# A change to a kernel

A Trainium2 kernel in raw Bass. Each change is traced through the code before it is run; then its result is given, and at the end why.

## The inputs

From the reference program:

~~~python
D_MODEL = 1024
BATCH = 1
SEQ = 512
DEPTH = 2
CTX_LEN = 256
GRID_W = 64
EPS = 1e-6
D_CONV = 512
CONV_WIDTH = 31
GLA_HEADS = 4
GLA_DK = 64
GLA_DV = 128
GLA_QK = GLA_HEADS * GLA_DK
GLA_V = GLA_HEADS * GLA_DV
GLA_RANK = 16
GLA_GATE_NORM = 16.0
GLA_CHUNK = 64
ATT_HEADS = 8
ATT_KV_HEADS = 2
ATT_GROUP = ATT_HEADS // ATT_KV_HEADS
ATT_HD = 64
ATT_Q = ATT_HEADS * ATT_HD
ATT_KV = ATT_KV_HEADS * ATT_HD
ATT_BLOCK = 128
ROPE_AXIS_DIM = ATT_HD // 2
ROPE_THETA = 10000.0
IN_SPLITS = (D_CONV, D_CONV, D_CONV,
             GLA_QK, GLA_QK, GLA_V, GLA_V, GLA_RANK, GLA_RANK,
             ATT_Q, ATT_KV, ATT_KV, ATT_Q,
             D_MODEL, D_MODEL, D_MODEL)
N_IN = sum(IN_SPLITS)
D_INNER = 2 * D_MODEL
D_MLSTM = D_INNER // 2
D_RET = D_INNER - D_MLSTM
N_HEADS_MLSTM = 4
N_HEADS_RET = 4
HD_M = D_MLSTM // N_HEADS_MLSTM
HD_R = D_RET // N_HEADS_RET
CONV_K = 4
CHUNK = 64
ROPE_BASE = 10000.0
D_IN_PROJ = 5 * D_MLSTM + 2 * N_HEADS_MLSTM + 4 * D_RET
def setup_inputs(seed=0):
    out = dict(first_inputs(seed))
    for name, value in second_inputs(seed + 1).items():
        if name != "x":
            out[name + "_2"] = value
    return out
def setup_inputs(seed=0):
    import zlib
    import numpy as np
    out = dict(_drawn_inputs(seed))
    spreads = {}
    factors = {'c_ctx': 2.73,
     'norm_g': 8.0,
     'b_mod': 6.256,
     'b_in': 8.0,
     'conv_dw_b': 8.0,
     'conv_ln_g': 8.0,
     'conv_ln_b': 8.0,
     'gla_b_gate': 7.698,
     'gla_norm_g': 8.0,
     'q_norm_g': 8.0,
     'k_norm_g': 8.0,
     'norm_g_2': 6.852,
     'conv_b_2': 190.577,
     'b_igate_2': 64.0,
     'gn_m_2': 60.093,
     'gn_r_2': 38.239,
     'final_g_2': 22.253}
    for name, (base, spread) in spreads.items():
        noise = np.random.default_rng([zlib.crc32(name.encode()), seed]).standard_normal(out[name].shape)
        drawn = base * np.exp(spread * noise) if base else spread * noise
        out[name] = jnp.asarray(drawn.astype(out[name].dtype))
    for name, factor in factors.items():
        out[name] = (out[name] * factor).astype(out[name].dtype)
    return out
~~~

## The kernel

This version passes the check below. Parts that the changes do not touch are left out, as marked.

~~~python
from contextlib import ExitStack
import numpy as np
import concourse.bass as bass
from concourse import mybir
F32 = mybir.dt.float32
I32 = mybir.dt.int32
ALU = mybir.AluOpType
ACT = mybir.ActivationFunctionType
AX = mybir.AxisListType
P = 128
D = 1024
KD = D // P
TC, TX = 256, 512
T = TC + TX
DEPTH = 2
EPS = 1e-6
HALF_PI = float(np.pi / 2)
C_VAL, C_GLU, C_CGATE, C_GQ, C_GK, C_GV, C_GG, C_LR, C_AQ, C_AK, C_AV, C_AG, C_M = (
    0, 512, 1024, 1536, 1792, 2048, 2560, 3072, 3104, 3616, 3744, 3872, 4384)
TAPS, PAD = 31, 15
# ... lines 21 to 24 left out
CH = 128
NCH = TX // CH
K_ID, K_HALF, K_ONE, K_PERM, K_CAUS, K_ANTI, K_NEG, K_DEC, K_XI, K_ZETA, K_GCH, K_FREQ, K_SEL, K_END = np.cumsum(
# ... lines 28 to 73 left out
    def core(n):
        for c in range(NCH):
            yield ([("ub", n)] if c == 0 and n < 4 else []) + [("scores", n, c)]
            yield [("values", n, c)]
            yield [("turn", n, c)]
# ... lines 79 to 92 left out
        self.nc, self.ctx, self.known, self.at, self.sems = nc, ctx, known, {}, {}
# ... lines 94 to 98 left out
        assert key not in self.at, key
        self.at[key] = (name, count)
# ... lines 101 to 107 left out
        self.m, self.eng, self.who, self.name, self.n = counts, eng, who, None, {}
    def stage(self, name):
        self.name = f"{self.who}_{name}"
        self.n.setdefault(self.name, 0)
    def tell(self, key=None):
        self.n[self.name] += 1
        if key is not None:
            self.m.mark(key, self.name, self.n[self.name])
        return self.m.sem(self.name), 1
    def link(self, ins, key=None):
        ins.then_inc(*self.tell(key))
        self.eng.wait_ge(self.m.sem(self.name), self.n[self.name])
def write_program(nc, I, out, known):
    with ExitStack() as ctx:
# ... lines 122 to 124 left out
        at = m.reached
        const = sb("const", [P, K_END])
        xT = sb("xT", [P, KD, T])
        hT = sb("hT", [P, KD, T])
        RING, SLOT = 4, 2048
        wring = sb("wring", [P, RING, SLOT])
        NSET = 7
# ... lines 132 to 139 left out
        small = sb("small", [P, 96])
        A0, A1, A2 = 12 * T, 13312, 3328
        arena = sb("arena", [P, A0 + A1 + A2])
# ... lines 143 to 150 left out
        res, _ = cut(0, 12, T)
        gq, o = cut(A0, 2, T)
        gk, o = cut(o, 2, T)
        gv, o = cut(o, 6, 512)
        lr, o = cut(o, T)
        bA, o = cut(o, T)
        bC, o = cut(o, T)
        bE, o = cut(o, T)
        bQ, o = cut(o, T)
        bK, o = cut(o, T)
        bS, o = cut(o, T)
        kst, o = cut(o, 6, P)
        ST, o = cut(o, 2, 256)
# ... lines 164 to 169 stand in the diff
        av, o = cut(o, 6, P)
# ... lines 171 to 176 left out
        UW = TC + TX + 4 * PAD
        up, o = cut(A0 + A1, 4, UW)
        UO = {"c": 0, "x": TC + 2 * PAD}
        cg, _ = cut(A0 + A1, 4, T)
        mT, o = cut(A0, KD, T)
        mg, o = cut(o, 6, T)
        my, o = cut(o, 6, T)
        assert o <= A0 + A1 + A2, o
        xin, _ = cut(A0, 6, D)
        rows, _ = cut(0, NSET, P)
        xout, _ = cut(0, 4, D)
# ... lines 188 to 211 left out
        ps = ctx.enter_context(nc.psum_tensor("ps", [P, 8, 512], F32))
        bank = [ps[:, i, :] for i in range(8)]
        NARROW, WIDE = {"A": [0, 1], "V": [2, 3]}, {"A": [0, 1, 4, 5], "V": [2, 3, 6, 7]}
        GLA_RINGS = {"A": [0, 1, 7], "V": [2, 3]}
        CELL = {"A": [0, 1, 4], "V": [2, 3, 5]}
        turn_of, last_on, bank_of = {"A": 0, "V": 0}, {}, {}
        ident = const[:, K_ID:K_ID + P]
        ones = const[:, K_ONE:K_ONE + P]
# ... lines 220 to 222 left out
        SEG = {"x": (TC, TX), "c": (0, TC)}
        def segs(l):
            return ["x", "c"] if l < DEPTH - 1 else ["x"]
# ... lines 226 to 236 left out
        N_G, B_MOD, B_IN, B_AQ, B_AG, B_M, CW_B, LN_G, LN_B, G_B, G_N, B_AK, QN, KN, B_LR = (
# ... lines 238 to 245 left out
        def _(eng):
            pe = Lane(m, eng, "pe")
            pe.stage("start")
            rings = [WIDE]
            def claim(*banks):
# ... lines 251 to 264 stand in the diff
                plan.append([parts(slot) if parts else [(slot, view)], None])
                landed[n % RING] += 16 * len(plan[n][0])
                eng.wait_ge(m.sem(f"w_slot{n % RING}"), landed[n % RING])
                return wring[:, n % RING, 0:K * C].rearrange("p (k c) -> p k c", c=C)
            def used(key):
                plan[-1][1] = key
            def wv(t, c0, C):
                return t[:, c0:c0 + C].rearrange("(k p) c -> p k c", p=P)
            def acc(parts):
                def mms(out):
                    for i, (o_, a, b_) in enumerate(parts):
                        last = eng.matmul(o_(out), a, b_, start=(i == 0), stop=(i == len(parts) - 1))
                    return last
                return mms
            def project(key, w, c, src, K, sg, ring="A", M=P):
# ... lines 280 to 293 stand in the diff
                for g, u0, nu in (("x", 2, 4), ("c", 0, 2)):
                    def mms(o_, k=k, u0=u0, nu=nu):
                        for u in range(nu):
                            last = eng.transpose(o_[:, u * P:(u + 1) * P], xin[:, u0 + u, k * P:(k + 1) * P], ident)
                        return last
                    job("A", ("xT", k, g), mms)
# ... lines 300 to 326 stand in the diff
                    claim(4, 5, 6)
                for half in range(2):
                    def mms(o_, half=half):
                        for u in range(3):
                            last = eng.transpose(o_[:, u * P:(u + 1) * P],
                                                 bS[:, (half * 3 + u) * P:(half * 3 + u + 1) * P], ident)
                        return last
                    eng.wait_ge(*at(("gla ks", key)))
                    job("A", ("kst", key, half), mms)
                order = [0, 1, 2, 3, 4, 5] if d == 0 else [1, 0, 5, 4, 3, 2]
                steps = [2 * u + c for u in order for c in ((0, 1) if d == 0 else (1, 0))]
# ... lines 338 to 343 stand in the diff
                        eng.wait_ge(*at(("gla ki", key)))
                        job("V", ("att", key, u), acc_two(key, slice(u * P, u * P + P)))
                att(order[0])
                for ui, u in enumerate(order):
                    sg = "c" if u < 2 else "x"
                    outs = sg in segs(l)
                    col0 = u * P if u < 2 else (u - 2) * P
                    att(order[ui + 1] if ui < 5 else None)
                    if outs:
                        eng.wait_ge(*at(("att masked", key, u)))
                        eng.wait_ge(*at(("gla v", l)))
# ... lines 355 to 361 left out
                        last.then_inc(*pe.tell(("att used", key, u)))
                    for c in ((0, 1) if d == 0 else (1, 0)):
                        ch = 2 * u + c
                        si = steps.index(ch)
                        if outs and si > 0:
                            eng.wait_ge(*at(("state", key, si)))
# ... lines 368 to 374 left out
                        if outs:
                            if si == 0:
                                m.mark(("state used", key, si), *m.at[("att used", key, u)])
                            else:
                                last.then_inc(*pe.tell(("state used", key, si)))
                        if si < 11:
                            eng.wait_ge(*at(("kst", key, 1)))
                            eng.wait_ge(*at(("gla v", l)))
                            job("V", ("con", key, si),
                                lambda o_: eng.matmul(o_[:, 0:256], kst[c * 64:c * 64 + 64, u, :],
                                                      gv[c * 64:c * 64 + 64, u, p * 256:p * 256 + 256],
# ... lines 386 to 392 stand in the diff
                        last = eng.matmul(o_[:, hh * P:(hh + 1) * P], bK[:, tk], bQz[hh][:, tk], start=True, stop=True)
                    return last
                return mms
            def gla_gate(l, p, d):
                pe.stage("gla_gate")
                for sg in ("x", "c"):
                    t0, n = SEG[sg]
                    eng.wait_ge(*at(("gup", l)))
                    eng.wait_ge(*at(("lr", l, "c", 1)))
                    job("A", ("z", (l, p, d), sg),
                        lambda o_: eng.matmul(o_[:, 0:n], gup[32 * d:32 * d + RANK, p * P:(p + 1) * P],
                                              lr[32 * d:32 * d + RANK, t0:t0 + n], start=True, stop=True))
            def gla_out_norm(l, p):
                pe.stage("gla_norm")
                for hh in range(2):
                    for sg in segs(l):
                        t0, n = SEG[sg]
                        eng.wait_ge(*at(("gla sq", l, 2 * p + hh)))
# ... lines 411 to 439 left out
                        def mms(o_, half=half):
                            for u in range(nb):
                                kt = half * nb + u
                                last = eng.transpose(o_[:, u * P:(u + 1) * P], pr[:, i % 3, kt * P:(kt + 1) * P], ident)
                            return last
# ... lines 445 to 449 left out
                    def mms(o_):
                        for kt in range(nkt):
                            last = eng.matmul(o_[r0:r0 + 64, 0:nq * P], av[:, kt, g * 64:(g + 1) * 64],
                                              pt[:, hn % 2, kt, 0:nq * P], start=(kt == 0), stop=(kt == nkt - 1))
                        return last
# ... lines 455 to 472 left out
            for l in range(DEPTH):
# ... lines 474 to 482 left out
                both = ["x", "c"]
                wi = I["w_in"][l]
                w = weights(wv(wi, C_LR, 32), KD, 32)
                for sg in both:
                    for d in range(2):
# ... lines 488 to 490 left out
                        job("A", ("lr", l, sg, d), acc([(lambda o_: o_[32 * d:32 * d + RANK, 0:n],
                                                         w[:, k, d * RANK:(d + 1) * RANK], hT[:, k, t0:t0 + n])
                                                        for k in range(KD)]))
# ... lines 494 to 499 stand in the diff
                    eng.wait_ge(*at("vrow in"))
                    for g0 in range(0, width, 256):
                        cw = min(256, width - g0)
                        w = weights(wv(wi, c0 + g0, cw), KD, cw)
                        for u in range(6):
# ... lines 505 to 547 stand in the diff
                        eng.wait_ge(*at(("hsq", l, name, j)))
                        job("A", ("hss", l, name, j, sg),
                            lambda o_: eng.matmul(o_[:, 0:n], const[:, K_HALF:K_HALF + P], sq[:, t0:t0 + n],
                                                  start=True, stop=True))
                    src = ak[:, j, TC:T] if name == "k" else res[:, 8 + j, TC:T]
                    eng.wait_ge(*at(("normed", l, name, j)))
                    job("V", ("rot", l, name, j),
                        lambda o_: eng.matmul(o_[:, 0:TX], const[:, K_PERM:K_PERM + P], src, start=True, stop=True))
# ... lines 556 to 578 stand in the diff
                        for j in range(2):
# ... lines 580 to 582 left out
                    for b_, nm in enumerate(("w_conv_out", "w_gla_out", "w_attn_out")):
                        if a == 0:
                            eng.wait_ge(*at(("branch", l, b_)))
# ... lines 586 to 604 left out
            for l in range(DEPTH):
                L = 2 + l
# ... lines 607 to 617 left out
                    def mms(o_):
                        for c in range(NCH):
                            for q_, r_ in enumerate((rI, rM, rF, rW)):
                                o4 = (c * 4 + q_) * 4
                                last = eng.transpose(o_[:, o4:o4 + 4], r_[0:4, c * P:(c + 1) * P], ident[0:4, 0:4])
                        return last
# ... lines 624 to 668 left out
                                def mms(o_):
                                    for j in range(2):
                                        last = eng.transpose(o_[:, j * P:(j + 1) * P], q[:, 2 + j, ts], ident)
                                    return last
# ... lines 673 to 712 left out
                    def mms(o_, u=u, half=half):
                        for k in range(4):
                            last = eng.transpose(o_[:, k * P:(k + 1) * P],
                                                 hT[:, half * 4 + k, TC + u * P:TC + (u + 1) * P], ident)
                        return last
# ... lines 718 to 720 left out
        def _(eng):
            act = Lane(m, eng, "act")
            act.stage("start")
            def fn(out_, in_, func, key=None, **kw):
                act.link(eng.activation(out_, in_, func, **kw), key)
            def evac(key, out_, lo, n, func=ACT.Copy, rows_=slice(0, P), **kw):
                eng.wait_ge(*at(("full", key)))
                fn(out_, bank_of[key][rows_, lo:lo + n], func, ("free", key), **kw)
            for k in range(KD):
                for g in ("x", "c"):
                    t0, n = SEG[g]
                    evac(("xT", k, g), xT[:, k, t0:t0 + n], 0, n)
# ... lines 733 to 742 stand in the diff
                             bias=col(s, B_MOD + f))
            def head_of_layer(L):
# ... lines 745 to 750 left out
                for c_, sg in sgs if L < 4 else ():
                    t0, n = SEG[sg]
                    for k in range(KD):
# ... lines 754 to 761 stand in the diff
                        kw = {"bias": col(l, b0 + j)} if b0 is not None else {}
                        evac((name, l, j, sg), dst[:, j, t1:t1 + n], 0, n, func, **kw)
            def gate_first(l, p, d):
# ... lines 765 to 773 stand in the diff
                    t0, n = SEG[sg]
                    evac(("z", prev, sg), bA[:, t0:t0 + n], 0, n, ACT.Identity, bias=col(l, G_B + 2 * d + p))
                fn(bE, bA, ACT.Abs)
                fn(bE, bE, ACT.Exp, scale=-1.0)
                fn(bE, bE, ACT.Ln, ("gla ln", prev), bias=1.0)
            def gate_second(l, p, d):
                act.stage("gla_gate")
# ... lines 781 to 790 stand in the diff
                for half in range(2):
                    evac(("kst", key, half), kst[:, half * 3:half * 3 + 3, :], 0, 384)
                    m.mark(("kst", key, half), *m.at[("free", ("kst", key, half))])
            def out_norm(l, p):
                act.stage("gla_norm")
                for hh, buf in ((0, bA), (1, bK)):
                    eng.wait_ge(*at(("gla core", (l, p, 1))))
                    for sg in segs(l):
                        t0, n = SEG[sg]
                        src = ps[:, 4 + hh, 0:512] if sg == "x" else ps[:, 6, hh * 256:hh * 256 + 256]
                        fn(buf[:, t0:t0 + n], src, ACT.Copy)
                    m.mark(("gla o", l, 2 * p + hh), act.name, act.n[act.name])
                m.mark(("gla out read", l, p), act.name, act.n[act.name])
                for hh in range(2):
                    for sg in segs(l):
                        t0, n = SEG[sg]
                        evac(("gss", l, 2 * p + hh, sg), bE[:, t0:t0 + n], 0, n, ACT.Sqrt, scale=1.0 / P, bias=eps[:, :])
# ... lines 808 to 832 left out
            for l in range(DEPTH):
# ... lines 834 to 836 left out
                both = ["x", "c"]
                act.stage("proj1")
                for sg in both:
                    for d in range(2):
                        t0, n = SEG[sg]
                        r = slice(32 * d, 32 * d + RANK)
                        evac(("lr", l, sg, d), lr[r, t0:t0 + n], 0, n, ACT.Identity, rows_=r, bias=cols[r, l, B_LR:B_LR + 1])
# ... lines 844 to 879 stand in the diff
                        evac(("ak", l, g, sg), ak[:, g, t0:t0 + n], 0, n, ACT.Identity, bias=col(l, B_AK + g))
# ... lines 881 to 886 stand in the diff
                        evac(("hss", l, name, j, sg), rs[:, t0:t0 + n], 0, n, ACT.Sqrt, bias=eps[:, :])
# ... lines 888 to 910 stand in the diff
                    if a:
# ... lines 912 to 928 left out
            for l in range(DEPTH):
                L = 2 + l
# ... lines 931 to 1014 left out
        def _(eng):
# ... lines 1016 to 1035 left out
            def norm(L):
# ... lines 1037 to 1039 left out
                if L < 4:
                    eng.wait_ge(*at(("free", (("mod", L), 11, 1))))
# ... lines 1042 to 1044 left out
                for c_, sg in sgs:
# ... lines 1046 to 1048 left out
                    for k in range(KD):
                        g = gsT[:, k, c_:c_ + 1] if L < 4 else col(6, k)
                        stt(hT[:, k, t0:t0 + n], xT[:, k, t0:t0 + n], g, rstd[:, t0:t0 + n], M_, M_,
# ... lines 1052 to 1069 stand in the diff
                last = bC[:, 63:T:64].unsqueeze(2).broadcast_to([P, 12, 64])
# ... lines 1071 to 1090 stand in the diff
                order = [0, 1, 2, 3, 4, 5] if d == 0 else [1, 0, 5, 4, 3, 2]
# ... lines 1092 to 1097 stand in the diff
                        return
                    if ui >= 2 and ("c" if order[ui - 2] < 2 else "x") in segs(l):
                        eng.wait_ge(*at(("att used", key, order[ui - 2])))
                    k = ("att", key, u)
                    eng.wait_ge(*at(("full", k)))
                    tt(AM[:, ui % 2, :].rearrange("p (a b) -> p a b", b=P),
                       bank_of[k][:, 0:256].rearrange("p (a b) -> p a b", b=P), mask, M_, ("free", k))
                    m.mark(("att masked", key, u), *m.at[("free", k)])
                masked(0)
# ... lines 1107 to 1112 stand in the diff
                        if si == 11:
                            continue
                        k = ("con", key, si)
                        eng.wait_ge(*at(("full", k)))
                        eng.wait_ge(*at(("gla dec", key)))
                        if si >= 1:
                            eng.wait_ge(*at(("state used", key, si - 1)))
# ... lines 1120 to 1126 stand in the diff
                dve.stage("gla_norm")
                t0 = 0 if l < DEPTH - 1 else TC
                for hh, buf in ((0, bA), (1, bK)):
                    h = 2 * p + hh
                    eng.wait_ge(*at(("gla o", l, h)))
                    tt(bC[:, t0:T], buf[:, t0:T], buf[:, t0:T], M_, ("gla sq", l, h))
                    for sg in segs(l):
                        eng.wait_ge(*at(("free", ("gss", l, h, sg))))
                    rcp(bE[:, t0:T], bE[:, t0:T], ("gss read", l, h))
                    tt(buf[:, t0:T], buf[:, t0:T], bE[:, t0:T], M_)
                    stt(res[:, 4 + h, t0:T], buf[:, t0:T], col(l, G_N), res[:, 4 + h, t0:T], M_, M_,
                        ("gla out done", l, p) if hh else ("gla half done", l, p))
            att_no = [0]
            def attend(l, sg):
# ... lines 1141 to 1143 left out
                for n_ in range(n_all + 2):
# ... lines 1145 to 1158 left out
                    if n_ >= 2:
# ... lines 1160 to 1164 left out
                        if qb == 0 and hn >= 2:
                            eng.wait_ge(*at(("full", owners[hn - 2])))
                        for half in range(2 if sg == "x" else 1):
                            k = ("pT", i, half)
                            eng.wait_ge(*at(("full", k)))
# ... lines 1170 to 1178 left out
            for l in range(DEPTH):
                if l == 0:
                    dve.stage("squares")
                    eng.wait_ge(*at(("free", ("xT", KD - 1, "c"))))
                    for k in range(KD):
                        squares(0, k)
# ... lines 1185 to 1200 stand in the diff
                for j, name in ((0, "k"), (1, "k"), (0, "q"), (1, "q"), (2, "q"), (3, "q")):
                    seg = ["x", "c"] if name == "k" else segs(l)
                    t0 = 0 if "c" in seg else TC
                    src = ak[:, j, :] if name == "k" else res[:, 8 + j, :]
                    g = col(l, KN) if name == "k" else small[:, 20 + l:21 + l]
                    for sg in seg:
                        eng.wait_ge(*at(("free", ("ak", l, j, sg) if name == "k" else ("aq", l, j, sg))))
# ... lines 1208 to 1213 left out
                    eng.wait_ge(*at(("full", k)))
# ... lines 1215 to 1219 left out
                        m.mark(("q ready", l, j, "c"), *m.at[("q ready", l, j, "x")])
# ... lines 1221 to 1233 stand in the diff
                    rcp(rs[:, t0:t0 + n], rs[:, t0:t0 + n])
                for j in range(4):
                    for sg in segs(l):
                        t0, n = SEG[sg]
# ... lines 1238 to 1246 stand in the diff
                for a in range(4):
                    eng.wait_ge(*at(("free", ("mgate", l, a, 2, 1, last))))
                    for b_ in range(3):
                        eng.wait_ge(*at(("free", ("mout", l, a, b_, 1, last))))
# ... lines 1251 to 1254 left out
                for j in range(KD):
                    for sg in segs(l):
                        t0, n = SEG[sg]
                        k = ("y", l, j, sg)
                        eng.wait_ge(*at(("full", k)))
# ... lines 1260 to 1284 left out
            for l in range(DEPTH):
                L = 2 + l
# ... lines 1287 to 1289 left out
                R = slice(0, 4)
# ... lines 1291 to 1387 left out
        def _(eng):
# ... lines 1389 to 1413 left out
            for l in range(DEPTH):
                L = 2 + l
# ... lines 1416 to 1539 left out
    const, gscan, rope, _ = shape_constants()
# ... lines 1541 to 1549 left out
    nc, _ = program(program(None)[1])
    r = _run(nc, [arrays], core_ids=[0])
    return r.results[0]["out_0"]
~~~

## The check

Each version is built for the chip and then run in the instruction-level simulator with its race detector on. The run must end, and the outputs must be finite and agree with the reference within bounds. A version can fail by a data race, a semaphore race, a deadlock, NaN or inf, wrong values, a read of memory that it has not written, or a refusal by the build. The simulator fills memory that was never written with NaN and refuses most reads of bytes that still belong to an earlier tile. The race detector takes semaphore waits and drains, with what follows from them, as order. Queue order serves between TensorE's matmuls and transposes, except in the row-tile case below; on another engine it does not order a compute instruction's write after an earlier compute instruction's read, whatever the distance. It also counts as data races, when nothing orders them, two engines on one PSUM bank and 32-partition quadrant, reads included; two matmuls from different row tiles of one tiling mode into one bank and quadrant; and two Pool instructions in which different Q7 cores both read or both write the same 16 partitions, the cores being counted from each operand's start partition. A wait on an engine's compute instruction covers its earlier compute instructions. Most reads of SBUF or PSUM bytes last written under another tensor's name are refused, padding included.

## Change 1, to the kernel above

~~~diff
--- before.py
+++ after.py
@@ -164,6 +164,7 @@
         AM, o = cut(o, 2, 256)
         assert o <= A0 + A1, o
         bQz = [bQ, rstd[:, :]]
+        dec = [small[:, 0:12], small[:, 72:84]]
         gup = sb("gup", [P, 256])
         gscan = sb("gscan", [P, T])
         ak, o = cut(A0, 2, T)
@@ -251,14 +252,16 @@
                 for b in banks:
                     if b in last_on:
                         eng.wait_ge(*at(("free", last_on.pop(b))))
-            def job(ring, key, mms):
+            def next_bank(ring, key):
                 turn_of[ring] += 1
                 b = rings[0][ring][turn_of[ring] % len(rings[0][ring])]
                 if b in last_on:
                     eng.wait_ge(*at(("free", last_on[b])))
                 last_on[b] = key
                 bank_of[key] = bank[b]
-                mms(bank[b]).then_inc(*pe.tell(("full", key)))
+                return b
+            def job(ring, key, mms):
+                mms(bank[next_bank(ring, key)]).then_inc(*pe.tell(("full", key)))
             def weights(view, K, C, parts=None):
                 n = len(plan)
                 slot = wring[:, n % RING, 0:K * C].rearrange("p (k c) -> p k c", c=C)
@@ -280,14 +283,25 @@
                 t0, n = SEG[sg]
                 job(ring, key, acc([(lambda o_: o_[0:M, 0:n], w[:, k, c:c + M], src[:, k, t0:t0 + n])
                                     for k in range(K)]))
-            def tiles(name, l, wt, c0, ntile, seg, src=hT, K=KD, ring="A", width=2):
-                for j0 in range(0, ntile, width):
-                    k = min(width, ntile - j0)
-                    w = weights(wv(wt, c0 + j0 * P, k * P), K, k * P)
-                    for j in range(k):
+            def tiles_by_part(name, l, wt, c0, ntile, seg, first=0):
+                for j0 in range(first, first + ntile, 2):
+                    w = weights(wv(wt, c0 + j0 * P, 2 * P), KD, 2 * P)
+                    for j in range(2):
                         for sg in seg:
-                            project((name, l, j0 + j, sg), w, j * P, src, K, sg, ring)
-                    used(("full", (name, l, j0 + k - 1, seg[-1])))
+                            t0, n = SEG[sg]
+                            key = (name, l, j0 + j, sg)
+                            b = next_bank("A", key)
+                            for k in range(KD):
+                                mm = eng.matmul(bank[b][:, 0:n], w[:, k, j * P:(j + 1) * P], hT[:, k, t0:t0 + n],
+                                                start=(k == 0), stop=(k == KD - 1))
+                                if k == KD - 1:
+                                    mm.then_inc(*pe.tell(("full", key)))
+                                if k % 2:
+                                    yield
+                    used(("full", (name, l, j0 + 1, seg[-1])))
+            def tiles(*a):
+                for _ in tiles_by_part(*a):
+                    pass
             eng.wait_ge(*at("const in"))
             eng.wait_ge(m.sem("x_in"), 16 * 2)
             for k in range(KD):
@@ -300,27 +314,28 @@
             eng.wait_ge(*at("rows in"))
             for s in range(NSET):
                 job("A", ("cols", s), lambda o_: eng.transpose(o_[:, 0:P], rows[:, s, :], ident))
-            def modulate(L, groups=None):
-                if L < 2:
-                    modulation(("mod", L), I["w_mod"][L], 0, 2, groups)
-                else:
-                    modulation(("mod", L), I["w_ada_2"][L - 2], 16, 1, groups)
-            def modulation(key, wt, col0, ncol, groups):
+            def modulate(L, groups=range(12)):
+                for _ in mod_by_part(L, groups):
+                    pass
+            def mod_by_part(L, groups):
+                key = ("mod", L)
+                wt, col0, ncol = (I["w_mod"][L], 0, 2) if L < 2 else (I["w_ada_2"][L - 2], 16, 1)
                 eng.wait_ge(*at(("cT",)))
-                for g in (groups or range(12)):
+                for g in groups:
                     w = weights(wv(wt, g * 256, 256), KD, 256)
                     for j in range(2):
                         job("A", (key, g, j), acc([(lambda o_: o_[:, 0:ncol], w[:, k, j * P:(j + 1) * P],
                                                     cT[:, col0 + k:col0 + k + 8 * (ncol - 1) + 1:8])
                                                    for k in range(KD)]))
                     used(("full", (key, g, 1)))
+                    yield
             def square_sum(L, k):
                 for i, sg in enumerate(["x", "c"] if L < 2 else ["x"]):
                     t0, n = SEG[sg]
                     eng.wait_ge(*at(("squares", L, sg, k)))
                     mm = eng.matmul(bank[4 + i][:, 0:n], ones, hT[:, k, t0:t0 + n], start=(k == 0), stop=(k == KD - 1))
                     mm.then_inc(*pe.tell(("ss", L, sg, k)))
-            def gla_core(l, p, d):
+            def gla_core(l, p, d, between, rate):
                 pe.stage("gla_core")
                 key = (l, p, d)
                 if d == 0:
@@ -338,6 +353,9 @@
                 accs = {"x": [bank[4], bank[5]], "c": [bank[6], bank[6]]}
                 if d == 0 and (l, p) != (0, 0):
                     eng.wait_ge(*at(("gla out read", l if p else l - 1, 1 - p)))
+                if d == 0:
+                    gla_gate(l, p, 1)
+                    pe.stage("gla_core")
                 def att(u):
                     if u is not None and ("c" if u < 2 else "x") in segs(l):
                         eng.wait_ge(*at(("gla qi", key)))
@@ -386,7 +404,11 @@
                                                       start=True, stop=True))
                             if not outs:
                                 m.mark(("state used", key, si), *m.at[("full", ("con", key, si))])
+                        for _ in range(rate):
+                            next(between, None)
                 m.mark(("gla core", key), *m.at[("state used", key, 11)])
+                for _ in between:
+                    pass
             def acc_two(key, tk):
                 def mms(o_):
                     for hh in range(2):
@@ -494,6 +516,8 @@
                 used(("full", ("lr", l, "c", 1)))
                 gla_gate(l, 0, 0)
                 pe.stage("proj1")
+                tiles("val", l, wi, C_VAL, 4, segs(l))
+                tiles("glu", l, wi, C_GLU, 4, segs(l))
                 tiles("gq", l, wi, C_GQ, 2, segs(l))
                 tiles("gk", l, wi, C_GK, 2, both)
                 def value_rows(name, c0, width, row, bc):
@@ -505,43 +529,32 @@
                             job("A", (name, l, g0 // 256, u), acc(
                                 [(lambda o_: o_[:, 0:cw], hT[:, k, u * P:(u + 1) * P], w[:, k, :]) for k in range(KD)]
                                 + [(lambda o_: o_[:, 0:cw], ones[row:row + 1, :], const[row:row + 1, K_SEL + bc + g0:K_SEL + bc + g0 + cw])]))
+                            yield
                         used(("full", (name, l, g0 // 256, 5)))
-                value_rows("gv", C_GV, 512, 32 * (l + 1), 0)
-                tiles("gg", l, wi, C_GG, 4, segs(l))
-                gla_core(l, 0, 0)
-                gla_gate(l, 0, 1)
-                pe.stage("proj1")
-                tiles("val", l, wi, C_VAL, 4, segs(l))
-                gla_core(l, 0, 1)
-                pe.stage("proj1")
-                tiles("glu", l, wi, C_GLU, 4, segs(l))
+                for _ in value_rows("gv", C_GV, 512, 32 * (l + 1), 0):
+                    pass
+                def keys_values():
+                    def twice(slot):
+                        return [(slot[:, :, g * P + hf * 64:g * P + hf * 64 + 64], wv(wi, C_AK + g * 64, 64))
+                                for g in range(2) for hf in range(2)]
+                    w = weights(None, KD, 256, twice)
+                    for g in range(2):
+                        for sg in both:
+                            project(("ak", l, g, sg), w, g * P, hT, KD, sg)
+                            yield
+                    used(("full", ("ak", l, 1, "c")))
+                    yield from value_rows("av", C_AV, 128, 96, l * P)
+                gla_core(l, 0, 0, tiles_by_part("gg", l, wi, C_GG, 4, segs(l)), 2)
+                gla_core(l, 0, 1, tiles_by_part("aq", l, wi, C_AQ, 2, segs(l)), 1)
                 gla_out_norm(l, 0)
                 gla_gate(l, 1, 0)
                 pe.stage("proj1")
-                tiles("aq", l, wi, C_AQ, 4, segs(l))
-                gla_core(l, 1, 0)
-                gla_gate(l, 1, 1)
-                pe.stage("proj1")
-                gla_core(l, 1, 1)
+                tiles("aq", l, wi, C_AQ, 2, segs(l), 2)
+                gla_core(l, 1, 0, mod_by_part(l + 1, range(0, 6)), 1)
+                gla_core(l, 1, 1, keys_values(), 1)
                 gla_out_norm(l, 1)
+                modulate(l + 1, range(6, 12))
                 pe.stage("attn_proj")
-                def twice(slot):
-                    out_ = []
-                    for g in range(2):
-                        for hf in range(2):
-                            c1 = g * P + hf * 64
-                            out_.append((slot[:, :, c1:c1 + 64], wv(wi, C_AK + g * 64, 64)))
-                    return out_
-                w = weights(None, KD, 256, twice)
-                for g in range(2):
-                    for sg in both:
-                        t0, n = SEG[sg]
-                        job("A", ("ak", l, g, sg), acc(
-                            [(lambda o_: o_[:, 0:n],
-                              w[:, k, g * P:(g + 1) * P],
-                              hT[:, k, t0:t0 + n]) for k in range(KD)]))
-                used(("full", ("ak", l, 1, "c")))
-                value_rows("av", C_AV, 128, 96, l * P)
                 for j, name in ((0, "k"), (1, "k"), (0, "q"), (1, "q"), (2, "q"), (3, "q")):
                     for sg in (both if name == "k" else segs(l)):
                         t0, n = SEG[sg]
@@ -556,23 +569,25 @@
                 if l < DEPTH - 1:
                     attend(l, "c")
                 attend(l, "x")
+                pe.stage("merge")
+                rings[0] = WIDE
+                tiles("ag", l, wi, C_AG, 4, segs(l))
                 pe.stage("conv_ln")
-                rings[0] = WIDE
                 for sg in segs(l):
                     t0, n = SEG[sg]
                     eng.wait_ge(*at(("conv", l)))
                     job("A", ("csum", l, sg), acc([(lambda o_: o_[:, 0:n], ones, res[:, j, t0:t0 + n])
                                                    for j in range(4)]))
+                pe.stage("merge")
+                tiles("cgate", l, wi, C_CGATE, 2, segs(l))
+                pe.stage("conv_ln")
                 for sg in segs(l):
                     t0, n = SEG[sg]
                     eng.wait_ge(*at(("conv squares", l, sg)))
-                    job("A", ("csq", l, sg), acc([(lambda o_: o_[:, 0:n], ones, mg[:, j, t0:t0 + n])
+                    job("A", ("csq", l, sg), acc([(lambda o_: o_[:, 0:n], ones, mT[:, j, t0:t0 + n])
                                                   for j in range(4)]))
                 pe.stage("merge")
-                modulate(l + 1)
-                pe.stage("merge")
-                tiles("ag", l, wi, C_AG, 4, segs(l))
-                tiles("cgate", l, wi, C_CGATE, 4, segs(l))
+                tiles("cgate", l, wi, C_CGATE, 2, segs(l), 2)
                 for a in range(4):
                     for b_ in range(3):
                         w = weights(wv(wi, C_M + b_ * D + a * 256, 256), KD, 256)
@@ -733,10 +748,10 @@
             for s in range(NSET):
                 evac(("cols", s), cols[:, s, :], 0, P)
             fn(cT[:, :], cols[:, 6, 8:32], ACT.Silu, ("cT",))
-            def modulate(L, groups=None):
+            def modulate(L, groups=range(12)):
                 act.stage("modulation")
                 s, ncol = (L, 2) if L < 2 else (L + 2, 1)
-                for g in (groups or range(12)):
+                for g in groups:
                     for j in range(2):
                         f = 2 * g + j
                         evac((("mod", L), g, j), modT[:, L % 2, f, 0:ncol], 0, ncol, ACT.Identity,
@@ -754,8 +769,8 @@
                         eng.wait_ge(*at(("h scaled", L, sg, k)))
                         fn(hT[:, k, t0:t0 + n], hT[:, k, t0:t0 + n], ACT.Identity,
                            ("h ready", L, sg) if k == KD - 1 else None, bias=modT[:, L % 2, k, c_:c_ + 1])
-            def tiles(name, l, dst, ntile, seg, func=ACT.Identity, b0=None, off=None):
-                for j in range(ntile):
+            def tiles(name, l, dst, ntile, seg, func=ACT.Identity, b0=None, off=None, first=0):
+                for j in range(first, first + ntile):
                     for sg in seg:
                         t0, n = SEG[sg]
                         t1 = off[sg] + PAD if off else t0
@@ -765,9 +780,8 @@
                 act.stage("gla_gate")
                 prev = (l, p, d)
                 i = l * 4 + p * 2 + d
-                if i:
-                    q = i - 1
-                    eng.wait_ge(*at(("gla ks", (q // 4, q // 2 % 2, q % 2))))
+                if d:
+                    eng.wait_ge(*at(("gla ki", (l, p, 0))))
                 if d == 0 and i:
                     eng.wait_ge(*at(("gla out done", (i - 1) // 4, (i - 1) // 2 % 2)))
                 for sg in ("x", "c"):
@@ -781,10 +795,14 @@
                 key = (l, p, d)
                 eng.wait_ge(*at(("gla cum", key)))
                 fn(bE, bC, ACT.Exp, ("gla e", key), scale=1.0 / 16)
-                fn(bK, bC, ACT.Exp, ("gla ek", key), scale=-1.0 / 16)
                 fn(bS, bS, ACT.Exp, ("gla es", key), scale=1.0 / 16)
                 end = bC[:, 63:T:64] if d == 0 else bC[:, 0:T:64]
-                fn(small[:, 0:12], end, ACT.Exp, ("gla dec", key), scale=1.0 / 16)
+                fn(dec[d], end, ACT.Exp, ("gla dec", key), scale=1.0 / 16)
+            def gate_third(l, p, d):
+                act.stage("gla_gate")
+                if d:
+                    eng.wait_ge(*at(("gla core", (l, p, 0))))
+                fn(bK, bC, ACT.Exp, ("gla ek", (l, p, d)), scale=-1.0 / 16)
             def kstate(l, p, d):
                 act.stage("gla_core")
                 key = (l, p, d)
@@ -844,36 +862,44 @@
                         m.mark(("lr", l, sg, d), *m.at[("free", ("lr", l, sg, d))])
                 gate_first(l, 0, 0)
                 act.stage("proj1")
+                eng.wait_ge(*at(("up zero", l)))
+                tiles("val", l, up, 4, segs(l), b0=B_IN, off=UO)
+                tiles("glu", l, res[:, 0:4, :], 4, segs(l), ACT.Sigmoid, B_IN + 4)
+                gate_second(l, 0, 0)
+                gate_third(l, 0, 0)
+                act.stage("proj1")
                 tiles("gq", l, gq, 2, segs(l), b0=B_IN + C_GQ // P)
                 tiles("gk", l, gk, 2, both, b0=B_IN + C_GK // P)
-                gate_second(l, 0, 0)
-                act.stage("proj1")
                 for g in range(2):
                     for u in range(6):
                         evac(("gv", l, g, u), gv[:, u, g * 256:(g + 1) * 256], 0, 256)
                 m.mark(("gla v", l), *m.at[("free", ("gv", l, 1, 5))])
-                tiles("gg", l, res[:, 4:8, :], 4, segs(l), ACT.Silu, B_IN + C_GG // P)
                 kstate(l, 0, 0)
                 gate_first(l, 0, 1)
                 act.stage("proj1")
-                eng.wait_ge(*at(("up zero", l)))
-                tiles("val", l, up, 4, segs(l), b0=B_IN, off=UO)
+                tiles("gg", l, res[:, 4:8, :], 1, segs(l), ACT.Silu, B_IN + C_GG // P)
                 gate_second(l, 0, 1)
+                act.stage("proj1")
+                tiles("gg", l, res[:, 4:8, :], 3, segs(l), ACT.Silu, B_IN + C_GG // P, first=1)
+                gate_third(l, 0, 1)
                 kstate(l, 0, 1)
                 act.stage("proj1")
-                tiles("glu", l, res[:, 0:4, :], 4, segs(l), ACT.Sigmoid, B_IN + 4)
+                tiles("aq", l, res[:, 8:12, :], 2, segs(l), b0=B_AQ)
                 out_norm(l, 0)
                 gate_first(l, 1, 0)
+                gate_second(l, 1, 0)
+                gate_third(l, 1, 0)
                 act.stage("proj1")
-                tiles("aq", l, res[:, 8:12, :], 4, segs(l), b0=B_AQ)
-                gate_second(l, 1, 0)
+                tiles("aq", l, res[:, 8:12, :], 2, segs(l), b0=B_AQ, first=2)
                 kstate(l, 1, 0)
                 gate_first(l, 1, 1)
+                modulate(l + 1, range(0, 3))
                 gate_second(l, 1, 1)
+                modulate(l + 1, range(3, 6))
+                gate_third(l, 1, 1)
                 kstate(l, 1, 1)
-                out_norm(l, 1)
                 act.stage("attn_proj")
-                eng.wait_ge(*at(("gla out done", l, 1)))
+                eng.wait_ge(*at(("gla ks", (l, 1, 1))))
                 for g in range(2):
                     for sg in both:
                         t0, n = SEG[sg]
@@ -881,6 +907,9 @@
                 for u in range(6):
                     evac(("av", l, 0, u), av[:, u, :], 0, P)
                 m.mark(("av", l), *m.at[("free", ("av", l, 0, 5))])
+                out_norm(l, 1)
+                modulate(l + 1, range(6, 12))
+                act.stage("attn_proj")
                 for j, name in ((0, "k"), (1, "k"), (0, "q"), (1, "q"), (2, "q"), (3, "q")):
                     for sg in (both if name == "k" else segs(l)):
                         t0, n = SEG[sg]
@@ -888,23 +917,28 @@
                 if l < DEPTH - 1:
                     attend(l, "c")
                 attend(l, "x")
+                act.stage("merge")
+                tiles("ag", l, mg, 4, segs(l), ACT.Silu, B_AG)
                 act.stage("conv_ln")
                 for sg in segs(l):
                     t0, n = SEG[sg]
                     evac(("csum", l, sg), sq[:, t0:t0 + n], 0, n, scale=1.0 / 512)
+                act.stage("merge")
+                tiles("cgate", l, cg, 2, segs(l), ACT.Silu, B_IN + C_CGATE // P)
+                act.stage("conv_ln")
                 for sg in segs(l):
                     t0, n = SEG[sg]
                     evac(("csq", l, sg), rs[:, t0:t0 + n], 0, n, ACT.Sqrt, scale=1.0 / 512, bias=eps[:, :])
+                act.stage("merge")
+                tiles("cgate", l, cg, 2, segs(l), ACT.Silu, B_IN + C_CGATE // P, first=2)
+                act.stage("conv_ln")
                 for j in range(4):
                     for sg in segs(l):
                         t0, n = SEG[sg]
                         eng.wait_ge(*at(("conv scaled", l, j, sg)))
                         fn(res[:, j, t0:t0 + n], res[:, j, t0:t0 + n], ACT.Silu, ("conv act", l, j, sg),
                            scale=col(l, LN_G + j), bias=col(l, LN_B + j))
-                modulate(l + 1)
                 act.stage("merge")
-                tiles("ag", l, mg, 4, segs(l), ACT.Silu, B_AG)
-                tiles("cgate", l, cg, 4, segs(l), ACT.Silu, B_IN + C_CGATE // P)
                 eng.wait_ge(*at(("branch", l, 2)))
                 eng.wait_ge(*at(("branch", l, 0)))
                 for a in range(4):
@@ -1052,18 +1086,11 @@
                             ("h scaled", L, sg, k))
                 if L == 4:
                     m.mark(("h ready", 4, "x"), *m.at[("h scaled", 4, "x", KD - 1)])
-            def gate(l, p, d):
+            def gate_first(l, p, d):
                 dve.stage("gla_gate")
                 key = (l, p, d)
-                i = l * 4 + p * 2 + d
                 eng.wait_ge(*at(("gla ln", key)))
                 stt(bA, bA, 0.0, bE, ALU.min, S_)
-                if i:
-                    q = i - 1
-                    eng.wait_ge(*at(("gla core", (q // 4, q // 2 % 2, q % 2))))
-                if d == 0 and i:
-                    q = (i - 1) // 2
-                    eng.wait_ge(*at(("gla out done", q // 2, q % 2)))
                 eng.wait_ge(*at("gscan in"))
                 dve.link(eng.tensor_tensor_scan(bC, gscan[:, :], bA, 0.0, M_, A_))
                 v3 = lambda x_: x_.rearrange("p (a b) -> p a b", b=64)
@@ -1071,20 +1098,24 @@
                 if d == 0:
                     tt(v3(bS), last, v3(bC), S_, ("gla cum", key))
                 else:
-                    tt(v3(bK), last, v3(bC), S_)
+                    tt(v3(bE), last, v3(bC), S_)
+                    eng.wait_ge(*at(("full", ("kst", (l, p, 0), 1))))
                     tt(bS, bC, bA, S_)
-                    tt(bC, bK, bA, A_, ("gla cum", key))
+                    tt(bC, bE, bA, A_, ("gla cum", key))
+            def gate_second(l, p, d):
+                dve.stage("gla_gate")
+                key = (l, p, d)
                 t0 = 0 if l < DEPTH - 1 else TC
-                eng.wait_ge(*at(("gla e", key)))
-                eng.wait_ge(*at(("free", ("gq", l, 1, segs(l)[-1]))))
+                eng.wait_ge(*at(("gla es", key)))
                 eng.wait_ge(*at(("free", ("gk", l, 1, "c"))))
+                tt(bS, gk[:, p, :], bS, M_, ("gla ks", key))
+                if d:
+                    eng.wait_ge(*at(("gla core", (l, p, 0))))
                 for hh in range(2):
                     r = slice(hh * 64, hh * 64 + 64)
                     stt(bQz[hh][r, t0:T], gq[r, p, t0:T], 0.125, bE[r, t0:T], M_, M_, ("gla qi", key) if hh else None)
                 eng.wait_ge(*at(("gla ek", key)))
                 tt(bK, gk[:, p, :], bK, M_, ("gla ki", key))
-                eng.wait_ge(*at(("gla es", key)))
-                tt(bS, gk[:, p, :], bS, M_, ("gla ks", key))
             def core(l, p, d):
                 dve.stage("gla_core")
                 key = (l, p, d)
@@ -1092,6 +1123,7 @@
                 steps = [2 * u + c for u in order for c in ((0, 1) if d == 0 else (1, 0))]
                 mask = const[:, K_CAUS:K_CAUS + P] if d == 0 else const[:, K_ANTI:K_ANTI + P]
                 mask = mask.unsqueeze(1).broadcast_to([P, 2, P])
+                gate_at = 1 if d == 0 else None
                 def masked(ui):
                     u = order[ui]
                     if not ("c" if u < 2 else "x") in segs(l):
@@ -1107,6 +1139,9 @@
                 for ui, u in enumerate(order):
                     if ui < 5:
                         masked(ui + 1)
+                    if ui == gate_at:
+                        gate_first(l, p, 1)
+                        dve.stage("gla_core")
                     for c in ((0, 1) if d == 0 else (1, 0)):
                         ch = 2 * u + c
                         si = steps.index(ch)
@@ -1120,7 +1155,7 @@
                         if si == 0:
                             cp(ST[:, 1, :], bank_of[k][:, 0:256], ("free", k))
                         else:
-                            stt(ST[:, (si + 1) % 2, :], ST[:, si % 2, :], small[:, ch:ch + 1], bank_of[k][:, 0:256],
+                            stt(ST[:, (si + 1) % 2, :], ST[:, si % 2, :], dec[d][:, ch:ch + 1], bank_of[k][:, 0:256],
                                 M_, A_, ("free", k))
                         m.mark(("state", key, si + 1), *m.at[("free", k)])
             def out_norm(l, p):
@@ -1185,16 +1220,13 @@
                 norm(l)
                 dve.link(eng.memset(bQz[0][64:128, :], 0.0))
                 dve.link(eng.memset(bQz[1][0:64, :], 0.0))
-                gate(l, 0, 0)
-                core(l, 0, 0)
-                gate(l, 0, 1)
-                core(l, 0, 1)
-                out_norm(l, 0)
-                gate(l, 1, 0)
-                core(l, 1, 0)
-                gate(l, 1, 1)
-                core(l, 1, 1)
-                out_norm(l, 1)
+                for p in range(2):
+                    gate_first(l, p, 0)
+                    gate_second(l, p, 0)
+                    core(l, p, 0)
+                    gate_second(l, p, 1)
+                    core(l, p, 1)
+                    out_norm(l, p)
                 m.mark(("branch", l, 1), *m.at[("gla out done", l, 1)])
                 dve.stage("rope")
                 eng.wait_ge(*at("rope in"))
@@ -1221,13 +1253,18 @@
                 if l < DEPTH - 1:
                     attend(l, "c")
                 attend(l, "x")
+                dve.stage("merge")
+                t0 = 0 if l < DEPTH - 1 else TC
+                last = segs(l)[-1]
+                eng.wait_ge(*at(("free", ("ag", l, 3, last))))
+                tt(res[:, 8:12, t0:T], res[:, 8:12, t0:T], mg[:, 0:4, t0:T], M_, ("branch", l, 2))
                 dve.stage("conv_ln")
                 for sg in segs(l):
                     t0, n = SEG[sg]
                     eng.wait_ge(*at(("free", ("csum", l, sg))))
                     mean = sq[:, t0:t0 + n].unsqueeze(1).broadcast_to([P, 4, n])
                     tt(res[:, 0:4, t0:t0 + n], res[:, 0:4, t0:t0 + n], mean, S_)
-                    tt(mg[:, 0:4, t0:t0 + n], res[:, 0:4, t0:t0 + n], res[:, 0:4, t0:t0 + n], M_, ("conv squares", l, sg))
+                    tt(mT[:, 0:4, t0:t0 + n], res[:, 0:4, t0:t0 + n], res[:, 0:4, t0:t0 + n], M_, ("conv squares", l, sg))
                 for sg in segs(l):
                     t0, n = SEG[sg]
                     eng.wait_ge(*at(("free", ("csq", l, sg))))
@@ -1238,9 +1275,6 @@
                         tt(res[:, j, t0:t0 + n], res[:, j, t0:t0 + n], rs[:, t0:t0 + n], M_, ("conv scaled", l, j, sg))
                 dve.stage("merge")
                 t0 = 0 if l < DEPTH - 1 else TC
-                last = segs(l)[-1]
-                eng.wait_ge(*at(("free", ("ag", l, 3, last))))
-                tt(res[:, 8:12, t0:T], res[:, 8:12, t0:T], mg[:, 0:4, t0:T], M_, ("branch", l, 2))
                 eng.wait_ge(*at(("free", ("cgate", l, 3, last))))
                 eng.wait_ge(*at(("conv act", l, 3, last)))
                 tt(res[:, 0:4, t0:T], res[:, 0:4, t0:T], cg[:, :, t0:T], M_, ("branch", l, 0))
~~~

### Trace

1. The hunks in order.
 - `dec` gives two decay vectors, `small[:, 0:12]` and `small[:, 72:84]`.
 - PE: `next_bank` is split out of `job`; `tiles_by_part` and `mod_by_part` become generators; `gla_core` takes `between, rate` and issues `gla_gate(l, p, 1)` itself when d is 0.
 - PE layer order: val and glu go first; gg, aq, modulation and ak/av run inside the four cores. After attention the order is ag, csum, two cgate tiles, csq, two cgate tiles.
 - ACT: the same reorder, `gate_third` is split off, and `tiles` takes `first`.
 - DVE: `gate` is split in two; `gate_first(l, p, 1)` sits in core d=0 at `ui == 1`; squares move from `mg` to `mT`; branch 2 moves earlier.

2. Half-finished accumulations. `tiles_by_part` yields after k=1,3,5,7, so core matmuls fall between parts of one group. Could one of them clear that group's bits? Inside the steps, core jobs use ring "V" (banks 2,3) and accumulators 4,5,6; the generator holds one of `GLA_RINGS["A"]`, 0,1,7. The kst and z jobs on "A" are all issued before the first `next(between, None)`. The Trainium skill's PSUM page limits a start flag's clearing to its own 2 KiB bank, so the open group keeps its bits.

3. Ring order between PE and ACT.
 - Core (l,0,0): PE issues kst 0,1, z x,c, then gg; ACT evacuates kst, z, gg 0, then gg 1 to 3.
 - For l=0, gg has 8 jobs of 4 yields, 32; 12 steps at rate 2 take 24, and `for _ in between` drains the rest.
 - ACT stops at `gate_second(l, 0, 1)` for "gla cum". DVE gives it at ui=1 after "gla ln" and `("full", ("kst", (l, p, 0), 1))`, both available without further core steps.
 - `gate_third` waits "gla core", marked on step 11. PE may stall there on a free gg bank, but ACT evacuates all gg before `gate_third`.
 - Cores (l,0,1), (l,1,0), (l,1,1) carry aq 0-1, modulation 0-5, then ak and av (4+6 yields in 12 steps); ACT evacuates in those orders. No cycle appears.

4. `bA` and `bE` during core d=0. ACT rewrites both in `gate_first(l,p,1)`, with the "gla ks" wait gone. The replacement is "gla ki" of (l,p,0), DVE's last instruction of `gate_second`, after the `stt` that read `bE` and the `tt`s that read `bA`. For d=0, p=1, "gla out done" follows all out_norm reads.

5. `bC` and `bS` during core d=0. DVE's new scan overwrites `bC` while the core runs. ACT's last `bC` reader for d=0 is `gate_third`, "gla ek", and DVE waited for it before "gla ki". `bS` is read by PE transposes; `eng.wait_ge(*at(("full", ("kst", (l, p, 0), 1))))` precedes `tt(bS, bC, bA, S_)`. Using `bE` as scratch is also ordered, since "gla ln" means ACT has finished there.

6. Decay. DVE reads `dec[0]` through core d=0 while ACT writes `dec[1]`; the ranges are disjoint. `dec[0]` is next written after "gla out done". Whether `small[:, 72:84]` has another live user lies in left-out lines.

7. `bK`, `bQ`, `ST`, `AM` for d=1. ACT's bK exp waits "gla core" of d=0. DVE waits it before `bQz`, which also puts its later ST and AM writes after PE's reads. `kst` is rewritten only after PE transposes that follow core d=0 in PE order.

8. Removed waits of `gate`. For p=1, d=0 the wait on "gla core" (l,0,1) is gone, but DVE's out_norm waits "gla o", and ACT reached that after "gla core". The gq wait is covered by waiting for gk's "c" tile: ACT evacuates gq first and links each instruction.

9. Riskiest alias: `ak` is `cut(A0, 2, T)`, the bytes of `gq`, and `av` follows on `gk[:, 0]`. ACT now evacuates them after only "gla ks" (l,1,1), while DVE still has `gq[r, 1]` and `gk[:, 1]` to read. Does anything order them?
 - l=0: PE's `att(order[0])` with u=1 is "c", included in segs, so "gla ki" is waited for before any ak job; ACT's wait on that job's full carries it.
 - l=1: segs is ["x"] and the order is [1,0,5,...], so att(1) and att(0) do not wait. Steps 0 and 1 issue ak g=0 x and c, which land on `gq[:, 0]`, last read in p=0. The second trip begins with `att(order[2])`, u=5, which waits "gla qi" and "gla ki". Only then, at step 2, comes g=1 on `gq[:, 1]`. `av` covers 768 columns, exactly `gk[:, 0]`, also finished with p=0.

10. Modulation moved up. L=1 writes `modT[:, 1]`; L=2 at l=1 writes `modT[:, 0]`, whose layer 0 users precede norm(1). Both sides issue groups 0-5, out_norm, then 6-11, and "free" of group 11 still closes the set before the next norm. Weight slots: no second `weights` call falls between a generator's call and its `used`, so `plan[-1]` is right.

11. Early val and glu. `up zero` is still waited before val. glu goes to `res[:, 0:4]`; at l=0 those bytes include `rows`, whose transposes preceded cT and norm. The Pool convolution's waits are left out.

12. The tail. ag writes `mg`, which overlays attention space, but each evacuation waits on a PE job issued after all attention matmuls. PE completes matmuls in order by the skill's tensor page, so their operand reads are over. DVE waits for the last ag before touching res 8:12 and then `mT`, so ak and av reads are over too. The first two cgate tiles overwrite `up`, after csum, whose PE job waited "conv". csq reads `mT` before DVE's later merge writes, since DVE waits "free" csq. ACT's mgate writes wait both branches, protecting `mg`. The placement of `sq` and `rs` is left out, so an overlap with `mT` cannot be settled; even at `mT[:, 3]` the mean of a segment is read before that segment's squares are written.

13. Indices. `first=2` gives PE columns c0+2·128 and ACT j=2,3 with bias b0+j, matching. `tiles` lost `src`, `K`, `ring` and `width`; no printed call uses them.

14. Weighing: no fault is found on printed lines. The riskiest access is ak g=1 over `gq[:, 1]` at l=1, closed by PE's "gla ki" wait in `att(order[2])` before step 2. What remains are the unseen users of `small` and the layout of `sq` and `rs`. The forecast is a pass.

Verdict before the run: it passes the check (chance of passing: 82 in 100).

### Result

The version passed the check.

## Why change 1 passed

A near version failed with a data race:

~~~text
RaceCondition: Single-core race (core 0)
WRITE(arena) without proper synchronization with prior op WRITE(arena) which is DVE instruction #420, but this WRITE is only synchronized with DVE instructions through #417.
Prior Instruction I-14922 : DVE TensorTensor wait:S[dve_conv_ln]>=1 out=[dt.float32@arena_set+20224:[[25856, 128], [768, 4], [1, 512]]] in=[dt.float32@arena_set+256:[[25856, 128], [768, 4], [1, 512]], dt.float32@arena_set+256:[[25856, 128], [768, 4], [1, 512]]] op=AluOpType.mult  update:S[dve_conv_ln]++1
[cut]
~~~

From that version to this one:

~~~diff
--- before.py
+++ after.py
@@ -585,5 +585,5 @@
                     t0, n = SEG[sg]
                     eng.wait_ge(*at(("conv squares", l, sg)))
-                    job("A", ("csq", l, sg), acc([(lambda o_: o_[:, 0:n], ones, my[:, j, t0:t0 + n])
+                    job("A", ("csq", l, sg), acc([(lambda o_: o_[:, 0:n], ones, mT[:, j, t0:t0 + n])
                                                   for j in range(4)]))
                 pe.stage("merge")
@@ -1265,5 +1265,5 @@
                     mean = sq[:, t0:t0 + n].unsqueeze(1).broadcast_to([P, 4, n])
                     tt(res[:, 0:4, t0:t0 + n], res[:, 0:4, t0:t0 + n], mean, S_)
-                    tt(my[:, 0:4, t0:t0 + n], res[:, 0:4, t0:t0 + n], res[:, 0:4, t0:t0 + n], M_, ("conv squares", l, sg))
+                    tt(mT[:, 0:4, t0:t0 + n], res[:, 0:4, t0:t0 + n], res[:, 0:4, t0:t0 + n], M_, ("conv squares", l, sg))
                 for sg in segs(l):
                     t0, n = SEG[sg]
~~~

The riskiest spot is the conv layer-norm scratch. The change sends two `cgate` tiles between `csum` and `csq`: the tensor queue issues them before `eng.wait_ge(*at(("conv squares", l, sg)))`. So ACT may fill `cg` with nothing ordering it against the vector engine's squares. The squares must therefore lie outside `cg`.

From the printed cuts, `cg` starts at A0 + A1 = 22528 and runs to 25600. `mT` starts at 9216, so `mT[:, 0:4]` ends at 12288, and no order is needed. Earlier users of those bytes, `ak` and `av` among them, are finished: the vector engine first waits for the last `ag` tile, issued after attention.

The near version put the squares in `my`, which starts at 19968. The message's write begins at 20224, which is `my` plus 256, the x segment. Its fourth plane covers 22528 to 23040, inside `cg[:, 0]`. The message does not name the later writer; it is likely ACT's evacuation of `cgate` tile 0, ordered only through vector instruction #417, before the squares at #420. The only lines that differ are the two that name `my` or `mT`.

The deciding rule is the checker's, shown by the message: two writes to the same bytes need an order. The overlap comes from the code.

The trace in hindsight. The forecast was right. One detail of step 4 is false: for d=0 no `tt` reads `bA`; its readers there are the first `stt` and the `tensor_tensor_scan`, and the two `tt`s that read it belong to d=1. Both true readers also precede "gla ki", so that step's conclusion stands. Step 12 decided the tail, but only partly: it set the early `cgate` tiles against `up` and `csum`, and ordered `mT` against attention and the later merge. It never compared the squares' bytes with `cg`, which is the risk the near version exposed. Step 9, the riskiest access by its own count, holds when recounted: `g=1` is issued at core step 2, after `att(order[2])` with u=5. Steps 6, 11 and 12 left open the other users of `small`, the convolution's waits and the layout of `sq` and `rs`; the pass shows no fault there in the simulator, and settles nothing about the chip.

To carry over. When a change moves evacuations between a scratch write and its read, compute the arena range of the scratch and of every buffer those evacuations fill, and check that they are disjoint or that a wait orders them.
